# A change to a kernel

A Trainium2 kernel in raw Bass. Each change is traced through the code before it is run; then its result is given, and at the end why.

## The inputs

From the reference program:

~~~python
D_MODEL = 2048
BATCH = 1
SEQ = 256
DEPTH = 2
HEAD_DIM = 128
ATTN_WIDTH = D_MODEL // 2
N_Q_HEADS = ATTN_WIDTH // HEAD_DIM
N_KV_HEADS = max(1, N_Q_HEADS // 4)
GQA_GROUP = N_Q_HEADS // N_KV_HEADS
KV_WIDTH = N_KV_HEADS * HEAD_DIM
WINDOW = 128
BLOCK = 128
GMLP_WIDTH = D_MODEL - ATTN_WIDTH
GMLP_HEAD_DIM = 128
N_GMLP_HEADS = GMLP_WIDTH // GMLP_HEAD_DIM
CHUNK = 128
IN_WIDTH = ATTN_WIDTH + 2 * KV_WIDTH + 2 * GMLP_WIDTH
D_FF = 5632
CONV_WIDTH = 3
ROPE_THETA = 10000.0
EPS = 1e-6
MASK_VALUE = -1e30
DEPTH_2 = 1
ATTN_HEAD_DIM = 64
D_ATTN = D_MODEL // 2
N_ATTN_HEADS = D_ATTN // ATTN_HEAD_DIM
ROT_DIM = ATTN_HEAD_DIM // 4
ROPE_THETA_2 = 500000.0
DILATED_PATTERNS = ((128, 1), (512, 4), (2048, 16))
ATTN_BLOCK = 128
SSM_HEAD_DIM = 64
D_SSM = D_MODEL // 2
N_SSM_HEADS = D_SSM // SSM_HEAD_DIM
SSM_GROUPS = 4
SSM_STATE = 128
CONV_WIDTH_2 = 4
SSD_CHUNK = 128
D_CONV = D_SSM + 2 * SSM_GROUPS * SSM_STATE
DT_MIN = 1e-3
DT_MAX = 1e-1
D_MIX = D_ATTN + D_SSM
def setup_inputs(seed=0):
    out = dict(first_inputs(seed))
    for name, value in second_inputs(seed + 1).items():
        if name != "x":
            out[name + "_2"] = value
    return out
def setup_inputs(seed=0):
    import zlib
    import numpy as np
    out = dict(_drawn_inputs(seed))
    spreads = {}
    factors = {'q_norm_g': 7.435,
     'k_norm_g': 7.569,
     'sink': 8.0,
     'sgu_ln_g': 8.0,
     'sgu_ln_b': 8.0,
     'b_s': 6.525,
     'attn_out_g': 4.281,
     'sgu_out_g': 4.956,
     'norm2_g': 4.859,
     'conv_b': 8.0,
     'g_mix_2': 3.328,
     'g_q_2': 8.0,
     'g_k_2': 8.0,
     'g_attn_out_2': 6.392,
     'conv_b_2': 4.388,
     'd_skip_2': 18.049,
     'g_ssm_out_2': 6.296,
     'g_cross_2': 8.0,
     'g_mem_2': 8.0,
     'g_cq_2': 8.0,
     'g_ck_2': 8.0,
     'g_mlp_2': 12.584}
    for name, (base, spread) in spreads.items():
        noise = np.random.default_rng([zlib.crc32(name.encode()), seed]).standard_normal(out[name].shape)
        drawn = base * np.exp(spread * noise) if base else spread * noise
        out[name] = jnp.asarray(drawn.astype(out[name].dtype))
    for name, factor in factors.items():
        out[name] = (out[name] * factor).astype(out[name].dtype)
    return out
~~~

## The kernel

This version passes the check below. Parts that the changes do not touch are left out, as marked.

~~~python
import math
from contextlib import ExitStack, contextmanager
import numpy as np
import concourse.bass as bass
from concourse import mybir
F32 = mybir.dt.float32
F32R = mybir.dt.float32r
I32 = mybir.dt.int32
ALU = mybir.AluOpType
ACT = mybir.ActivationFunctionType
AX_X = mybir.AxisListType.X
P = 128
T = 256
TB = T // P
D = 2048
KC = D // P
# ... lines 17 to 19 left out
PIECE = KC * P
W_SLOTS = 4
# ... lines 22 to 45 left out
PIECES = P_FF2 + BLOCKS2 * (UP2 + DOWN)
# ... lines 47 to 53 left out
NK = 1373
# ... lines 55 to 73 left out
def build(nc, x, xT, weights, wdt, params1, params2, consts, consts1, w_s, b_s, mem, positions, out):
    ctx = ExitStack()
    with ctx:
        sem = lambda name: ctx.enter_context(nc.semaphore(name))
# ... lines 78 to 84 left out
        w_hi = fixed("w_hi", [W_SLOTS, PIECE], F32R)
        w_lo = fixed("w_lo", [W_SLOTS, PIECE], F32R)
        w_raw = at("w_raw", [W_SLOTS, PIECE], F32, place["at"] - 4 * W_SLOTS * PIECE)
        xs = fixed("x_stream", [TB, D])
# ... lines 89 to 105 left out
        cst = fixed("consts_sb", [NK])
# ... lines 107 to 173 left out
        ones = cst[:, K_ONES:K_ONES + P]
        ident = cst[:, K_ID:K_ID + P]
        rot2 = cst[:, K_ROT:K_ROT + P]
        logc = cst[:, K_LOGC:K_LOGC + 2 * T]
        tri = cst[:, K_TRI:K_TRI + 3 * P]
# ... lines 179 to 185 left out
            return ps[:, a:a + n // 2, :].rearrange("p b (c t) -> p (b c) t", t=T)
        raw_in = [sem(f"raw_in{s}") for s in range(W_SLOTS)]
        consts_in = sem("consts_in")
        positions_in = sem("positions_in")
        x_in = [sem(f"x_in{j}") for j in range(4)]
        prm_in = sem("prm_in")
        sgu_w_in = sem("sgu_w_in")
        mem_in = sem("mem_in")
        hi_done = sem("hi_done")
        w_ready = sem("w_ready")
        acc_done = sem("acc_done")
        acc_free = sem("acc_free")
        act_hi_done = sem("act_hi_done")
        act_ready = sem("act_ready")
# ... lines 200 to 206 stand in the diff
            sem(n) for n in ("x_turned", "x_squares", "x_ms", "x_root", "x_factors"))
        diag_ready, row_ready, row_copied = sem("diag_ready"), sem("row_ready"), sem("row_copied")
        up_copied, up_turned, relu_squared = sem("up_copied"), sem("up_turned"), sem("relu_squared")
        gates_summed = sem("gates_summed")
        gains_ready = sem("gains_ready")
        x_summed = sem("x_summed")
        sums_ready = sem("sums_ready")
        ms_ready = sem("ms_ready")
        root_ready = sem("root_ready")
        rows_ready = sem("rows_ready")
        spread_ready = sem("spread_ready")
        dve_step = sem("dve_step")
        act_step = sem("act_step")
        conv_base = sem("conv_base")
# ... lines 221 to 248 left out
        class Chain:
            def __init__(self, eng, semaphore):
                self.eng, self.sem, self.base, self.n = eng, semaphore, 0, 0
            def __call__(self, ins):
                self.n += 1
                ins.then_inc(self.sem, 1)
                self.eng.wait_ge(self.sem, self.base + self.n)
            @contextmanager
            def loop(self, count, per):
                base, n = self.base, self.n
                with self.eng.Fori(0, count) as i:
                    self.base, self.n = base + n + i * per, 0
                    yield i
                    assert self.n == per, (self.n, per)
                self.base, self.n = base, n + count * per
        block = ctx.enter_context(nc.Block())
        @block.sync
        def _(sp):
            x_parts = xT.rearrange("(c p) t -> p c t", p=P)
            half = PIECE // 2
            sp.dma_start(w_raw[:, 0, 0:half], weights[0, :, 0:half]).then_inc(half_in, 16)
            sp.dma_start(x_fm[:, 0:4], x_parts[:, 0:4]).then_inc(x_in[0], 16)
# ... lines 271 to 279 stand in the diff
                    sp.wait_ge(acc_done, W_SLOTS * i + (s + 1 - W_SLOTS))
                    sp.dma_start(w_raw[:, s], piece).then_inc(raw_in[s], 16)
            y = out.rearrange("(b p) d -> p b d", p=P)
            for j in range(DOWN):
                sp.wait_ge(added, S_END - DOWN + j + 1)
                cols = slice(512 * j, 512 * j + 512)
                sp.dma_start(y[:, :, cols], xs[:, :, cols]).then_inc(out_done, 16)
            sp.wait_ge(out_done, 16 * DOWN)
        @block.gpsimd
# ... lines 289 to 296 stand in the diff
            def add_squares(squared, summed, i, src, norm=None):
                if i == 0:
                    if norm is not None:
                        pool.wait_ge(sums_ready, norm + 1)
                    G.tensor_tensor(sqa[:], src, src, ALU.mult).then_inc(x_squared, 1)
                    pool.wait_ge(x_squared, squared + 1)
                    return
                G.tensor_tensor(sqt[:], src, src, ALU.mult).then_inc(x_squared, 1)
                pool.wait_ge(x_squared, squared + (i + 1))
                G.tensor_tensor(sqa[:], sqa[:], sqt[:], ALU.add).then_inc(x_summed, 1)
                pool.wait_ge(x_summed, summed + i)
            for i in range(7):
                pool.wait_ge(first_squares, (i + 1) // 2 + 1)
                if i:
# ... lines 311 to 316 stand in the diff
                pool.wait_ge(acc_free, W0 + 4)
                pool.dma_start(wst[:], w_s[l]).then_inc(sgu_w_in, 16)
                pool.wait_ge(bias_cleared, 1)
                pool.dma_start(bst[0:8, :], b_s[l]).then_inc(sgu_w_in, 16)
                pool.wait_ge(gains_ready, 2 * l + 2)
                pool.wait_ge(sums_ready, N0 + 2)
                for part, (c0, n) in enumerate(((K1, KV_HEADS), (Q1, HEADS))):
                    G.tensor_tensor(sqk1[:, c0:c0 + n], proj[:, c0:c0 + n],
                                    over(cos_g[:, 1 - part], n), ALU.mult).then_inc(qk_cos, 1)
                for i in range(3):
                    pool.wait_ge(gelu_done, 16 * l + 2 * i + 4)
                    if i:
                        pool.wait_ge(gates_summed, 3 * l + i)
                    G.tensor_tensor(sqa[:], sqa[:] if i else proj[:, G1:G1 + 2],
                                    proj[:, G1 + 2 * i + 2:G1 + 2 * i + 4], ALU.add).then_inc(gates_summed, 1)
# ... lines 332 to 346 left out
                G.tensor_tensor(dst[:], proj[:, c0:c0 + 8], over(cos_g2[:, 1 - part], 8), ALU.mult).then_inc(qk_cos, 1)
            for n in range(4):
                pool.wait_ge(heads_copied, LAYERS * 2 + n + 1)
                add_squares(SQ0, SU0, n, proj[:, Q2 + 2 * n:Q2 + 2 * n + 2], N0 - 1)
            pool.wait_ge(act_ready, KC + LAYERS * PREPS + KC)
            mem_parts = mem.rearrange("(c p) t -> p c t", p=P)
            for j in range(4):
                if j:
                    pool.wait_ge(mem_in, 16 * j)
                pool.dma_start(mem_sb[:, 4 * j:4 * j + 4], mem_parts[:, 4 * j:4 * j + 4]).then_inc(mem_in, 16)
            pool.wait_ge(mem_in, 64)
            for i in range(8):
                add_squares(SQ0 + 4, SU0 + 3, i, mem_sb[:, 2 * i:2 * i + 2], N0 + 2)
        @block.tensor
        def _(pe):
# ... lines 362 to 369 stand in the diff
                o = ps[:, s, 0:T]
                for c in chunks:
# ... lines 372 to 379 stand in the diff
                if chunks[-1] == KC - 1:
                    last.then_inc(acc_done, 1)
            def opening(p, w, ready, sums=None, turn=None):
                for s in range(3):
                    if sums is not None and s == 0:
                        pe.wait_ge(added, sums - 1)
                    elif sums is not None and s == 2:
                        turn()
                    wide(p + s, w + s, s, A_IN, ready if s == 0 else None, range(8))
                for part in range(8, KC, 4):
                    for s in range(3):
                        wide(p + s, w + s, s, A_IN, ready if s == 0 else None, range(part, part + 4))
            def factor_row(n):
                pe.wait_ge(diag_ready, n + 1)
                mm(ps[:, 7, 0:T], ones, tmp[:], start=True, stop=True).then_inc(row_ready, 1)
            def tokens(p, s, acts, c0, bank, first=True, last=True):
                pe.wait_ge(w_ready, p + 1)
                for b in range(TB):
                    o = ps[:, bank + b, :]
                    for c in range(4):
                        a_hi, a_lo = (a[:, c0 + c, b * P:(b + 1) * P] for a in acts)
                        hi, lo = w_hi[:, s, c * 512:(c + 1) * 512], w_lo[:, s, c * 512:(c + 1) * 512]
# ... lines 402 to 411 left out
            def x_quarter(j, sums, ready):
                pe.wait_ge(added, sums)
                pe.wait_ge(act_ready, ready)
                turned(4 + 2 * (j % 2), xs, j).then_inc(x_turned, 1)
# ... lines 416 to 432 left out
            def per_head(n, o, sq, chunks, per_row=1, base=K_SEL):
                pe.wait_ge(squares_ready, n)
                for c in range(chunks):
                    row = c // per_row
                    if base == K_SEL:
                        pick = cst[:, K_SEL + 15 - row:K_SEL + 31 - row]
                    else:
                        pick = cst[:, K_SEL2 + 30 - 2 * row:K_SEL2 + 62 - 2 * row]
                    last = mm(o, pick, sq[:, c], start=c == 0, stop=c == chunks - 1)
                last.then_inc(sums_ready, 1)
            def mixed(p, group, acts, ready=None):
                for q in range(2):
                    if ready is not None:
                        pe.wait_ge(act_ready, ready + 4 * q + 4)
                    tokens(p + q, (p + q) % W_SLOTS, acts, 4 * q, 2 * (group % 2), q == 0, q == 1)
# ... lines 448 to 465 left out
            def probs_T(n, bank, s):
                pe.wait_ge(probs_ready, n + 1)
                for kb in range(TB):
                    for i in range(4):
                        for b in range(TB):
                            o = (kb * 4 + i) * T + b * P
                            last = nc.tensor.transpose(
                                ps[:, bank + o // 512, o % 512:o % 512 + P],
                                s[:, i, b * T + kb * P:b * T + kb * P + P], ident)
                last.then_inc(probsT_ready, 1)
            M_IN = (mix_hi, mix_lo)
            for l in range(LAYERS):
                P0, N0, S0, A0, SU0 = l * LAYER_PIECES, l * NORMS + 1, l * 2, l * PREPS, l * SUMMED + 7
                W0, D0 = l * IN1, l * LAYER_SUMS + 1
# ... lines 480 to 486 stand in the diff
                    factor_row(0)
                wide(P0 + 3, W0 + 3, 3, A_IN)
# ... lines 489 to 494 stand in the diff
                            last = nc.tensor.transpose(ps[:, 4, (kb * 2 + h) * P:(kb * 2 + h + 1) * P],
                                                       proj[:, V1 + h, kb * P:(kb + 1) * P], ident)
                    last.then_inc(vT_ready, 1)
                    pe.wait_ge(gains_ready, 2 * l + 2)
                    mm(ps[:, 7, :], rot_g[:, 1], proj[:, K1:K1 + 2], start=True, stop=True).then_inc(qk_rotated, 1)
                    pe.wait_ge(squares_ready, S0 + 1)
                    for h in range(HEADS):
                        for b in range(TB):
                            last = mm(ps[:, 5, 2 * h + b:2 * h + b + 1], sqk1[:, Q1 + h, b * P:(b + 1) * P],
                                      ones[:, 0:1], start=True, stop=True)
                    last.then_inc(sums_ready, 1)
                    mm(ps[:, 6, :], ones, sqk1[:, K1:K1 + 2], start=True, stop=True).then_inc(sums_ready, 1)
                def rotated_queries():
                    pe.wait_ge(vt_copied, l + 1)
# ... lines 509 to 585 left out
                for j in range(4):
                    if j < 2:
                        pe.wait_ge(acc_free, W0 + 4 + IN1 - 2 + 2 * j)
# ... lines 589 to 594 left out
                for j in range(4):
# ... lines 596 to 599 left out
                    tokens(p, p % W_SLOTS, A_IN, 0, 2 * (j % 2), True, False)
# ... lines 601 to 607 left out
                    tokens(p + 1, (p + 1) % W_SLOTS, A_IN, 4, 2 * (j % 2), False, True)
                U0, H0, D1 = 2 * l * BLOCKS1, l * BLOCKS1, D0 + 8
                def turned_up(b, half):
                    pe.wait_ge(up_copied, U0 + 2 * b + half + 1)
                    turned(4 + 2 * half, (gr, ur)[half], 0).then_inc(up_turned, 1)
                def step(b, par, first=False):
                    p = F0 + UP1 + (b - 1) * (UP1 + DOWN)
                    for half in range(2):
                        pe.wait_ge(added, D1 + 4 * (b - 2) + 3 + half)
                        for q in range(4):
                            tokens(p + 4 * half + q, q, B_IN, 4 * q, 2 * half, q == 0, q == 3)
                            if half == 0 and q == 0 and first:
                                turned_up(b - 1, 1)
                            elif half == 1 and q == 0:
# ... lines 622 to 624 left out
                    for j in range(DOWN):
                        pe.wait_ge(added, D1 + 4 * (b - 1) + j - 1)
                        tokens(p + UP1 + j, j, (h_hi[:, 1 - par], h_lo[:, 1 - par]), 0, 2 * (j % 2))
# ... lines 628 to 630 left out
                for half in range(2):
                    pe.wait_ge(added, D1 - 1 + half)
                    for q in range(4):
                        if half == 0:
                            pe.wait_ge(act_ready, A0 + 2 * KC + 4 * q + 4)
                        tokens(F0 + 4 * half + q, q, B_IN, 4 * q, 2 * half, q == 0, q == 3)
                        if q == 0 and half == 0:
# ... lines 638 to 679 left out
            def query_key_sums2():
                pe.wait_ge(squares_ready, S0 + 1)
                for b in range(TB):
                    for c in range(8):
                        last = mm(ps[:, 6, b * HEADS2 + 2 * c:b * HEADS2 + 2 * c + 2], sq_q2[:, c, b * P:(b + 1) * P],
                                  cst[:, K_SEL2 + 30:K_SEL2 + 32], start=True, stop=True)
                last.then_inc(sums_ready, 1)
                per_head(S0 + 2, ps[0:32, 7, 0:T], sq_k2, 8, base=K_SEL2)
# ... lines 688 to 701 left out
            def values_transposed():
                pe.wait_ge(qk_roped, B0 + 2)
                pe.wait_ge(negmax_ready, B0 + 1)
                pe.wait_ge(acc_free, 4 + W_IN2 + XBC2)
# ... lines 706 to 711 left out
            def head_scores2(n):
                pe.wait_ge(qk_roped, B0 + 2)
                for i in reversed(range(4)):
                    h = 4 * n + i
                    half = slice(64 * (h % 2), 64 * (h % 2) + 64)
                    if i == 0 and n:
                        pe.wait_ge(heads_copied, B0 + n)
                    for b in range(TB):
                        last = mm(ps[:, 4 + i, b * T:(b + 1) * T], proj[half, Q2 + h // 2, b * P:(b + 1) * P],
                                  proj[half, K2 + h // 2], start=True, stop=True)
# ... lines 722 to 842 left out
            for j in range(4):
                if j < 2:
                    pe.wait_ge(acc_free, W_IN2 + 4 + IN2 - 2 + 2 * j)
# ... lines 846 to 898 left out
            pe.wait_ge(acc_free, 4 + W_END)
# ... lines 900 to 921 left out
            def step2(b, par, first=False):
# ... lines 923 to 928 left out
                for j in range(DOWN):
                    pe.wait_ge(added, S_FF2 + 4 * (b - 1) + j - 1)
                    tokens(p + UP2 + j, j, (h_hi[:, 1 - par], h_lo[:, 1 - par]), 0, 2 * (j % 2))
# ... lines 932 to 949 left out
        def _(act):
            A = nc.scalar.activation
            step = Chain(act, act_step)
            def split(p, s):
                act.wait_ge(raw_in[s], 4 * (p - s) + 16)
                A(w_hi[:, s], w_raw[:, s], ACT.Identity).then_inc(hi_done, 1)
            def rounded(dst, src, gain):
                return A(dst, src, ACT.Identity, scale=gain)
# ... lines 958 to 973 left out
            def softmax_scaled(n, s, buf):
                act.wait_ge(shares_ready, n + 1)
                for i in range(4):
                    for b in range(TB):
                        tile = s[:, i, b * T:(b + 1) * T]
                        last = A(tile, tile, ACT.Identity, scale=buf[:, 5, 2 * i + b:2 * i + b + 1])
                last.then_inc(probs_ready, 1)
            def copy_probs(n, bank, dst):
                act.wait_ge(probsT_ready, n + 1)
                A(dst[:], psb(bank, 8), ACT.Identity).then_inc(probsT_copied, 1)
            def copy_heads(n, bank, dst, chunks):
                act.wait_ge(heads_ready, n + 1)
                A(dst, psb(bank, chunks), ACT.Identity).then_inc(heads_copied, 1)
            def x_squared(n, j, sums):
                act.wait_ge(added, sums)
                for b in range(TB):
# ... lines 990 to 992 left out
                    A(x_sq, xs[:, b, 512 * j:512 * j + 512], ACT.Square, accum_out=sst[:, b, j:j + 1]).then_inc(x_squares, 1)
            def x_hi(n, j, dst, gains):
                act.wait_ge(x_turned, n + j + 1)
                for c in range(4):
                    src = ps[:, 4 + 2 * (j % 2) + c // 2, c % 2 * T:(c % 2 + 1) * T]
                    rounded(dst[:, 4 * j + c], src, gains(4 * j + c)).then_inc(act_hi_done, 1)
            def x_root_of(n):
                act.wait_ge(x_ms, n + 1)
                A(tk[:, 1, 0:2], tk[:, 0, 0:2], ACT.Sqrt).then_inc(x_root, 1)
            half = PIECE // 2
            act.wait_ge(half_in, 16)
            A(w_hi[:, 0, 0:half], w_raw[:, 0, 0:half], ACT.Identity).then_inc(half_hi, 1)
            act.wait_ge(gains_in, 16)
            for j in range(4):
                act.wait_ge(x_in[j], 16)
                prep(act_hi, x_fm, range(4 * j, 4 * j + 4), lambda c: prm1[:, C_N1 + c:C_N1 + c + 1])
# ... lines 1009 to 1018 stand in the diff
                P0, N0, A0, M0 = l * LAYER_PIECES, l * NORMS + 1, l * PREPS, l * NP1
                W0, D0, X0 = l * IN1, l * LAYER_SUMS + 1, 8 * l
                g1 = lambda col, n=1: prm1[:, M0 + col:M0 + col + n]
                next_gain = lambda c: prm1[:, (l + 1) * NP1 + C_N1 + c:(l + 1) * NP1 + C_N1 + c + 1]
                if l == 0:
                    tick(P0, 0)
# ... lines 1025 to 1030 stand in the diff
                    act.wait_ge(acc_free, W0 + m + 5)
                    A(proj[:, m], proj[:, m], ACT.Gelu_apprx_tanh).then_inc(gelu_done, 1)
                def query_key_squares():
                    act.wait_ge(acc_free, W0 + 4 + G1)
                    A(sqk1[:], proj[:, Q1:Q1 + 10], ACT.Square).then_inc(squares_ready, 1)
                    root_of(N0, dst=qf[:, 1], src=qf[:, 0])
                    root_of(N0 + 1, dst=kf[:, 1], src=kf[:, 0])
                def gate_squares():
                    act.wait_ge(centered, l + 1)
                    act.wait_ge(probsT_ready, 2 * l + 1)
                    A(sqg[:], proj[:, G1:G1 + 8], ACT.Square).then_inc(squares_ready, 1)
                def gate_affine():
                    act.wait_ge(vn_scaled, l + 1)
                    for c in range(8):
                        v = proj[:, G1 + c]
                        last = A(v, v, ACT.Identity, scale=g1(C_LNG + c), bias=g1(C_LNB + c))
# ... lines 1047 to 1052 left out
                def copy_gate():
                    act.wait_ge(vnT_ready, l + 1)
                    A(vnt[:].rearrange("p a h t -> p (a h) t"), ps[:, 4:8, :].rearrange("p b (c t) -> p (b c) t", t=P),
                      ACT.Identity).then_inc(vnt_copied, 1)
# ... lines 1057 to 1109 left out
                col = lambda b, c, half, t: prm1[:, bass.ds(M0 + C_CONV + b * 32 + (2 * c + half) * 4 + t, 1)]
                def copy(b, half, p):
                    act.wait_ge(acc_done, p)
                    for t in range(TB):
                        last = A((gr, ur)[half][:, t], ps[:, 2 * half + t, :], ACT.Identity, scale=r_x[:, t:t + 1])
                    last.then_inc(up_copied, 1)
                def base(b, half):
                    act.wait_ge(up_turned, U0 + 2 * b + half + 1)
                    for c in range(4):
                        last = A((ga, ua)[half][:, c], ps[:, 4 + 2 * half + c // 2, c % 2 * T:(c % 2 + 1) * T], ACT.Identity,
                                 scale=col(b, c, half, 1), bias=col(b, c, half, 3))
                        if c % 2:
                            last.then_inc(conv_base, 1)
# ... lines 1123 to 1125 left out
                def hidden_hi(b, par):
                    act.wait_ge(h_ready, H0 + b + 1)
                    A(h_hi[:, par], hm[:], ACT.Identity).then_inc(h_hi_done, 1)
                def up(p, b, par, first=False):
                    for k in range(UP1):
                        tick(p + k, k % 4)
                        if first and k == 1:
                            base(b - 1, 1)
                        elif k == (2 if first else 0):
                            hidden_hi(b - 1, 1 - par)
                        elif k == 3:
                            copy(b, 0, p + 4)
                        elif k == 5:
                            base(b, 0)
                        elif k == 6:
                            silu(b)
                        elif k == 7:
                            copy(b, 1, p + 8)
                def step1(b, par, first=False, last=False):
# ... lines 1145 to 1155 stand in the diff
                x_hi(X0, 3, actb_hi, ffn_gain)
                x_root_of(2 * l)
                tick(F0 + 2, 2)
                tick(F0 + 3, 3)
                act.wait_ge(x_factors, 2 * l + 1)
                copy(0, 0, F0 + 4)
                for k in range(4, UP1):
                    tick(F0 + k, k % 4)
                    if k == 5:
                        base(0, 0)
                    elif k == 6:
                        silu(0)
                copy(0, 1, F0 + 8)
                step1(1, 1, True)
                with act.Fori(0, (BLOCKS1 - 3) // 2) as i:
# ... lines 1171 to 1191 left out
            def query_key_squares2():
                act.wait_ge(acc_free, 4 + W_IN2 + V2)
# ... lines 1194 to 1198 left out
            def conv_last_tap(c):
                act.wait_ge(acc_free, W_IN2 + XBC2 + c + 5)
                if c >= 2:
                    act.wait_ge(cv_silu, c - 1)
                A(cv[:, c % 2], proj[:, XBC2 + c], ACT.Identity, scale=e(E_CONV + 5 * c + 3),
# ... lines 1204 to 1207 left out
            def silu_z(c):
                act.wait_ge(acc_free, W_IN2 + Z2 + c + 5)
# ... lines 1210 to 1288 left out
            A(wdt_hi[:, 0:256], wdt_sb[:], ACT.Identity)
            A(wdt_hi[:, 256:], wdt_sb[:, 0:112], ACT.Identity).then_inc(wdt_hi_done, 1)
# ... lines 1291 to 1336 left out
            act.wait_ge(acc_free, 4 + W_CQ)
# ... lines 1338 to 1343 left out
            act.wait_ge(acc_free, 4 + W_CV)
# ... lines 1345 to 1353 left out
            A(act_hi[:, 0:4], psb(4, 4), ACT.Identity).then_inc(co_hi_done, 1)
# ... lines 1355 to 1371 left out
            def hidden2(b, par):
# ... lines 1373 to 1376 left out
                A(h_hi[:, par], hm[:], ACT.Identity).then_inc(h_hi_done, 1)
            def step2(b, par, first=False):
                p = P_FF2 + UP2 + (b - 1) * (UP2 + DOWN)
                for k in range(UP2 + DOWN):
                    tick(p + k, k % 4)
                    if first and k == 1:
                        hidden2(b - 1, 1 - par)
                    elif k == 3:
                        copy2(b, p + 4, 4)
                    elif k == 5:
                        hidden2(b, par)
# ... lines 1388 to 1395 left out
            for p in range(PIECES - AHEAD, PIECES):
                split(p, p % W_SLOTS)
        @block.vector
        def _(dve):
            V = nc.vector
            tt, stt, ts = V.tensor_tensor, V.scalar_tensor_tensor, V.tensor_scalar
            step = Chain(dve, dve_step)
            hi_of = lambda ap: ap.bitcast(F32)
            def split(p, s):
                dve.wait_ge(hi_done, p + 1)
                tt(w_lo[:, s], w_raw[:, s], hi_of(w_hi[:, s]), ALU.subtract).then_inc(w_ready, 1)
            def inverse_root(k, o, y, dim, rows=slice(0, P), bufs=(ms, root, tmp)):
# ... lines 1408 to 1413 left out
                step(tt(tmp[rows], tmp[rows], ms[rows], ALU.mult))
                return stt(y[rows], tmp[rows], 1.5, y[rows], ALU.add, ALU.mult)
            def prep(k0, dst, src, cols, gains):
                for i, c in enumerate(cols):
                    dve.wait_ge(act_hi_done, k0 + i + 1)
                    stt(dst[1][:, c], src(c), gains(c), hi_of(dst[0][:, c]), ALU.mult, ALU.subtract).then_inc(act_ready, 1)
            A_IN, B_IN = (act_hi, act_lo), (actb_hi, actb_lo)
            def x_lo(k0, j, dst, gains):
                for c in range(4):
# ... lines 1423 to 1426 left out
                    stt(dst[1][:, m], src, gains(m), hi_of(dst[0][:, m]), ALU.mult, ALU.subtract).then_inc(act_ready, 1)
# ... lines 1428 to 1431 left out
            def x_inverse(n):
# ... lines 1433 to 1435 left out
                step(tt(tk[:, 2, 0:2], tk[:, 2, 0:2], tk[:, 0, 0:2], ALU.mult))
# ... lines 1437 to 1450 left out
            def evac_scaled(p, s, dst, factors=rstd):
                dve.wait_ge(acc_done, p + 1)
                tt(dst, ps[:, s, 0:T], factors, ALU.mult).then_inc(acc_free, 1)
            def add_scaled(p, j, r):
                dve.wait_ge(acc_done, p + 1)
                for b in range(TB):
                    dst = xs[:, b, 512 * j:512 * j + 512]
                    last = stt(dst, ps[:, 2 * (j % 2) + b, :], r[:, b:b + 1], dst, ALU.mult, ALU.add)
                last.then_inc(added, 1)
            def add_plain(p, j):
                dve.wait_ge(acc_done, p + 1)
                dst, bank = xs[:, :, 512 * j:512 * j + 512], 2 * (j % 2)
                tt(dst, dst, ps[:, bank:bank + 2, :], ALU.add).then_inc(added, 1)
            def softmax_max(n, bank, s, buf, factors, mask=None, sink=None):
# ... lines 1465 to 1475 left out
                if sink is not None:
                    two = sink[:, :, None].to_broadcast([P, 4, TB])
                    m = buf[:, 4].rearrange("p (h b) -> p h b", b=TB)
                    step(tt(m, m, two, ALU.max))
                    tt(buf[:, 2].rearrange("p (h b) -> p h b", b=TB), two, m, ALU.subtract)
                ts(buf[:, 0], buf[:, 4], -1.0, None, ALU.mult).then_inc(negmax_ready, 1)
            def softmax_norm(n, buf, sink=False):
                dve.wait_ge(exps_ready, n + 1)
                if sink:
                    step(tt(buf[:, 1], buf[:, 1], buf[:, 3], ALU.add))
                V.reciprocal(buf[:, 5], buf[:, 1]).then_inc(shares_ready, 1)
            def roped(c0, n, sin, cos_half, bank, part):
# ... lines 1488 to 1490 left out
                step(tt(q, psb(bank, n), over(sin, n), ALU.mult))
                tt(q, q, cos_half, ALU.add).then_inc(qk_roped, 1)
            def tick(p, s):
                split(p + AHEAD, (s + AHEAD) % W_SLOTS)
            for bank in range(4):
                V.memset(soft[:, 0, bank, 0:1], 0.0).then_inc(acc_free, 1)
            V.memset(soft[:, 1, 0, 0:1], 0.0).then_inc(added, 1)
            V.memset(bst[:], 0.0).then_inc(bias_cleared, 1)
            half = PIECE // 2
            dve.wait_ge(half_hi, 1)
            tt(w_lo[:, 0, 0:half], w_raw[:, 0, 0:half], hi_of(w_hi[:, 0, 0:half]), ALU.subtract).then_inc(half_ready, 1)
            dve.wait_ge(gains_in, 16)
            for j in range(4):
                dve.wait_ge(x_in[j], 16)
                if j == 1:
# ... lines 1506 to 1513 stand in the diff
                g1 = lambda col, n=1: prm1[:, M0 + col:M0 + col + n]
                next_gain = lambda c: prm1[:, (l + 1) * NP1 + C_N1 + c:(l + 1) * NP1 + C_N1 + c + 1]
                if l == 0:
# ... lines 1517 to 1523 stand in the diff
                for s in range(4):
# ... lines 1525 to 1530 stand in the diff
                for m in range(4, G1):
                    evac_scaled(P0 + m, m % 4, proj[:, m])
                    tick(P0 + m, m % 4)
                sin1 = cst1[:, J_SIN:J_SIN + T]
                def keys():
                    dve.wait_ge(vT_ready, l + 1)
                    V.tensor_copy(vt1[:].rearrange("p a b t -> p (a b t)"), ps[:, 4, :]).then_inc(vt_copied, 1)
                    dve.wait_ge(qk_rotated, 2 * l + 1)
                    tt(k_sin[:], psb(7, 2), over(sin1, 2), ALU.mult).then_inc(keys_out, 1)
                    step(inverse_root(N0, ps[:, 5, 0:HEADS * TB], qf[:, 3], P, bufs=(qf[:, 0], qf[:, 1], qf[:, 2])))
                    step(ts(qf[:, 3], qf[:, 3], P ** -0.5, None, ALU.mult))
                    step(inverse_root(N0 + 1, ps[:, 6, :], kf[:, 3], P, bufs=(kf[:, 0], kf[:, 1], kf[:, 2])))
                    k = proj[:, K1:K1 + 2]
                    dve.wait_ge(qk_cos, 2 * l + 1)
                    dve.wait_ge(keys_out, l + 1)
                    step(tt(k, k_sin[:], sqk1[:, K1:K1 + 2], ALU.add))
                    tt(k, k, kf[:, 3].rearrange("p (h t) -> p h t", t=T), ALU.mult).then_inc(qk_roped, 1)
# ... lines 1548 to 1557 left out
                def scale_gate():
                    step(inverse_root(N0 + 2, ps[:, 6, 0:T], nrm, 1024))
                    tt(gv, gv, over(nrm, 8), ALU.mult).then_inc(vn_scaled, 1)
# ... lines 1561 to 1563 left out
                def attention_lo(cs):
                    for c in cs:
                        dve.wait_ge(act_hi_done, A0 + KC + c + 1)
                        stt(mix_lo[:, c], proj[:, Q1 + c], g1(C_AG + c), hi_of(mix_hi[:, c]), ALU.mult,
                            ALU.subtract).then_inc(act_ready, 1)
                def gated_values(a, b):
# ... lines 1570 to 1572 left out
                    tt(u, u, psb(4, 8)[:, a:b], ALU.mult).then_inc(gated, 1)
# ... lines 1574 to 1612 left out
                for m in range(1, KC):
                    if m % 2:
                        dve.wait_ge(x_tokens_in, 16)
# ... lines 1616 to 1622 left out
                col = lambda b, c, half, t: prm1[:, bass.ds(M0 + C_CONV + b * 32 + (2 * c + half) * 4 + t, 1)]
                def taps(b, half, t):
                    dst, bank = (ga, ua)[half], 4 + 2 * half
                    src = lambda c: ps[:, bank + c // 2, c % 2 * T + t:c % 2 * T + t + T - 1]
                    for c in range(4):
                        if t == 0 and c % 2 == 0:
                            dve.wait_ge(conv_base, 2 * U0 + 4 * b + 2 * half + c // 2 + 1)
                        out = dst[:, c, 1 - t:T - t]
                        last = stt(out, src(c), col(b, c, half, 2 * t), out, ALU.mult, ALU.add)
                    if t == 0:
                        step(last)
                    else:
                        last.then_inc(conv_done, 1)
                def gated_hidden(b):
                    dve.wait_ge(conv_done, U0 + 2 * b + 2)
                    dve.wait_ge(silu_done, H0 + b + 1)
                    tt(hm[:], gs[:], ua[:], ALU.mult).then_inc(h_ready, 1)
                def hidden_lo(b, par):
                    dve.wait_ge(h_hi_done, H0 + b + 1)
                    tt(h_lo[:, par], hm[:], hi_of(h_hi[:, par]), ALU.subtract).then_inc(h_split, 1)
                def step1(b, par, first=False, last=False):
                    p = F0 + UP1 + (b - 1) * (UP1 + DOWN)
                    for k in range(UP1):
                        tick(p + k, k % 4)
                        if first and k == 1:
                            taps(b - 1, 1, 0)
                            taps(b - 1, 1, 1)
                            gated_hidden(b - 1)
                        elif k == (2 if first else 1):
                            hidden_lo(b - 1, 1 - par)
                        elif k == 5:
# ... lines 1654 to 1669 stand in the diff
                x_lo(A0 + 2 * KC, 3, B_IN, ffn_gain)
                x_inverse(2 * l)
                for k in range(2, UP1):
                    tick(F0 + k, k % 4)
                    if k == 5:
                        taps(0, 0, 0)
                        taps(0, 0, 1)
                step1(1, 1, True)
                with step.loop((BLOCKS1 - 3) // 2, 4) as i:
                    step1(2 * i + 2, 0)
                    step1(2 * i + 3, 1)
                step1(BLOCKS1 - 1, 0, last=True)
                P2 = P0 + LAYER_PIECES
                for j in range(4):
                    add_plain(P2 - 4 + j, j)
# ... lines 1685 to 1697 left out
            tt(wdt_lo[:, 0:256], wdt_sb[:], hi_of(wdt_hi[:, 0:256]), ALU.subtract)
            tt(wdt_lo[:, 256:], wdt_sb[:, 0:112], hi_of(wdt_hi[:, 256:]), ALU.subtract).then_inc(wdt_ready, 1)
# ... lines 1700 to 1702 left out
            def rotation_tables():
# ... lines 1704 to 1715 left out
                step(tt(ang[:, 2], ang[:, 2], ang[:, 3], ALU.subtract))
# ... lines 1717 to 1721 left out
            def biased_steps():
                dve.wait_ge(dt_sums, 1)
                step(tt(dtf[r16], ps[r16, 6, 0:T], rstd[r16], ALU.mult))
# ... lines 1725 to 1746 left out
            def keys_scaled():
                dve.wait_ge(spread_ready, 1)
                k = proj[:, K2:K2 + 8]
                tt(k, k, psb(4, 8), ALU.mult).then_inc(qk_normed, 1)
# ... lines 1751 to 1765 left out
            def attention_lo2(cs):
                for c in cs:
                    dve.wait_ge(act_hi_done, A0 + KC + c + 1)
                    stt(mix_lo[:, c], proj[:, Q2 + c], e(E_AG + c), hi_of(mix_hi[:, c]), ALU.mult,
                        ALU.subtract).then_inc(act_ready, 1)
            def masked_products():
                dve.wait_ge(cb_ready, 1)
                tt(cbm[:], ps[:, 4:8, 0:3 * P], over(tri, 4), ALU.mult).then_inc(cbm_ready, 1)
            def scaled_inputs():
                dve.wait_ge(xT_ready, 1)
                dve.wait_ge(dtt_copied, 1)
                tt(xdt[:].rearrange("p a (h d) -> p (a h) d", d=64), ps[:, 4:8, :].rearrange("p b (h d) -> p (b h) d", d=64),
# ... lines 1778 to 1790 left out
            def masked(g):
                dve.wait_ge(decay_done, g + 1)
                dve.wait_ge(cbm_ready, 1)
                tt(dec[:, g % 2], dec[:, g % 2], over(cbm[:, g], 4), ALU.mult).then_inc(decay_masked, 1)
# ... lines 1795 to 1878 left out
            def times_z(cols, groups):
                dve.wait_ge(skipped, groups)
                dve.wait_ge(z_silu, cols.stop)
                tt(y[:, cols], y[:, cols], proj[:, Z2:Z2 + 8][:, cols], ALU.mult).then_inc(y_done, 1)
# ... lines 1883 to 1894 left out
            for g in range(SSM_GROUPS):
                y2 = y[:, 2 * g:2 * g + 2]
                tt(y2, y2, over(psb(6, 4)[:, g], 2), ALU.mult).then_inc(mixed_ready, 1)
# ... lines 1898 to 1927 left out
            tt(gains, e(E_CQG), e(E_CKG), ALU.mult).then_inc(gains_ready, 1)
# ... lines 1929 to 1957 left out
            tt(act_lo[:, 0:4], psb(4, 4), hi_of(act_hi[:, 0:4]), ALU.subtract).then_inc(co_ready, 1)
# ... lines 1959 to 1971 left out
            def hidden_lo2(b, par):
                dve.wait_ge(h_hi_done, H0 + b + 1)
                tt(h_lo[:, par], hm[:], hi_of(h_hi[:, par]), ALU.subtract).then_inc(h_split, 1)
            def step2(b, par, first=False):
                p = P_FF2 + UP2 + (b - 1) * (UP2 + DOWN)
                for k in range(UP2):
                    tick(p + k, k)
                    if first and k == 1:
                        hidden_lo2(b - 1, 1 - par)
                for k in range(DOWN):
                    add_plain(p + UP2 + k, k)
                    tick(p + UP2 + k, k)
                    if k == 2:
                        hidden_lo2(b, par)
# ... lines 1986 to 2020 left out
def constants():
# ... lines 2022 to 2050 left out
    consts = np.concatenate([np.ones((P, P), f), eye, rot2, logc, tri, sel, sel2], axis=1)
    consts1 = np.concatenate([rot1, mask1, cos1, sin1], axis=1)
    assert consts.shape[1] == NK and consts1.shape[1] == NJ
    return consts, consts1, freq
def kernel(**inputs):
# ... lines 2056 to 2058 left out
    consts, consts1, freq = constants()
    weights = np.empty((PIECES, P, PIECE), np.float32)
    at = 0
    def put(pieces):
        nonlocal at
        pieces = pieces.reshape(-1, P, PIECE)
        weights[at:at + len(pieces)] = pieces
# ... lines 2066 to 2091 left out
    for l in range(LAYERS):
        taps = np.concatenate([a["conv_w"][l], a["conv_b"][l][None]])
        taps = taps.reshape(4, 2, BLOCKS1, 4, P).transpose(4, 2, 3, 1, 0).reshape(P, -1)
        layers += [columns(a["norm1_g"][l]), columns(a["q_norm_g"][l]), columns(a["k_norm_g"][l]),
                   repeated(a["sink"][l]), columns(a["sgu_ln_g"][l]), columns(a["sgu_ln_b"][l]),
                   columns(a["attn_out_g"][l]), columns(a["sgu_out_g"][l]), columns(a["norm2_g"][l]), taps]
    params1 = np.concatenate(layers + [columns(a["g_mix_2"][0])], axis=1)
    two = lambda v: np.tile(columns(v)[:, 0:1] if v.size == P else v.reshape(-1, 1), (P // v.size, 1))
    taps = np.concatenate([a["conv_w_2"][0], a["conv_b_2"][0][None]]).reshape(5, 16, P).transpose(2, 1, 0).reshape(P, -1)
    params2 = np.concatenate([
        columns(a["g_mix_2"][0]), two(a["g_q_2"][0]), two(a["g_k_2"][0]), columns(a["g_attn_out_2"][0]),
        columns(a["g_ssm_out_2"][0]), columns(a["g_cross_2"][0]), columns(a["g_mem_2"][0]),
        two(a["g_cq_2"][0]), two(a["g_ck_2"][0]), columns(a["g_mlp_2"][0]), taps,
        columns(np.repeat(a["d_skip_2"][0], 64)), padded(a["dt_bias_2"][0]), padded(a["a_log_2"][0]), freq], axis=1)
    assert params1.shape[1] == LAYERS * NP1 + KC and params2.shape[1] == NP2
    arrays = {
        "x": a["x"][0], "xT": a["x"][0].T, "weights": weights, "wdt": wdt, "params1": params1, "params2": params2,
        "consts": consts, "consts1": consts1, "w_s": a["w_s"].transpose(0, 3, 1, 2),
# ... lines 2110 to 2118 left out
~~~

## The check

Each version is built for the chip and then run in the instruction-level simulator with its race detector on. The run must end, and the outputs must be finite and agree with the reference within bounds. A version can fail by a data race, a semaphore race, a deadlock, NaN or inf, wrong values, a read of memory that it has not written, or a refusal by the build. The simulator fills memory that was never written with NaN and refuses most reads of bytes that still belong to an earlier tile.

## Change 1, to the kernel above

~~~diff
--- before.py
+++ after.py
@@ -200,7 +200,8 @@
         squares_ready = sem("squares_ready")
         x_squared = sem("x_squared")
         x_tokens_in, wdt_in, wdt_hi_done, wdt_ready = (sem(n) for n in ("x_tokens_in", "wdt_in", "wdt_hi_done", "wdt_ready"))
-        first_squares, gains_in, bias_cleared = sem("first_squares"), sem("gains_in"), sem("bias_cleared")
+        first_squares, gains_in, bias_cleared, ones_in = (
+            sem(n) for n in ("first_squares", "gains_in", "bias_cleared", "ones_in"))
         half_in, half_hi, half_ready = sem("half_in"), sem("half_hi"), sem("half_ready")
         added = sem("added")
         x_turned, x_squares, x_ms, x_root, x_factors = (
@@ -271,9 +272,10 @@
             sp.dma_start(w_raw[:, 0, half:], weights[0, :, half:]).then_inc(raw_in[0], 16)
             for j in range(1, 4):
                 sp.dma_start(x_fm[:, 4 * j:4 * j + 4], x_parts[:, 4 * j:4 * j + 4]).then_inc(x_in[j], 16)
-            for s in range(1, W_SLOTS):
+            sp.dma_start(w_raw[:, 1, 0:half], weights[1, :, 0:half]).then_inc(half_in, 16)
+            sp.dma_start(w_raw[:, 1, half:], weights[1, :, half:]).then_inc(raw_in[1], 16)
+            for s in range(2, W_SLOTS):
                 sp.dma_start(w_raw[:, s], weights[s]).then_inc(raw_in[s], 16)
-            sp.dma_start(xs[:], x.rearrange("(b p) d -> p b d", p=P)).then_inc(x_tokens_in, 16)
             with sp.Fori(1, PIECES // W_SLOTS) as i:
                 for s in range(W_SLOTS):
                     piece = weights[sp.snap(W_SLOTS * i + s)]
@@ -289,8 +291,9 @@
         def _(pool):
             pool.dma_start(prm1[:, 0:KC], params1[:, 0:KC]).then_inc(gains_in, 16)
             pool.wait_ge(x_in[3], 16)
+            pool.dma_start(cst[:], consts).then_inc(ones_in, 16)
+            pool.wait_ge(raw_in[3], 16)
             pool.dma_start(prm1[:, KC:], params1[:, KC:]).then_inc(prm_in, 16)
-            pool.dma_start(cst[:], consts).then_inc(consts_in, 16)
             pool.dma_start(cst1[:], consts1).then_inc(consts_in, 16)
             pool.dma_start(prm2[:, 0:NP2], params2).then_inc(consts_in, 16)
             G = nc.gpsimd
@@ -311,6 +314,8 @@
                     pool.wait_ge(x_summed, i)
                 G.tensor_tensor(sqa[:], sqa[:] if i else sq_x[:, 0:2], sq_x[:, 2 * i + 2:2 * i + 4],
                                 ALU.add).then_inc(x_summed, 1)
+            pool.wait_ge(acc_free, 4 + 2)
+            pool.dma_start(xs[:], x.rearrange("(b p) d -> p b d", p=P)).then_inc(x_tokens_in, 16)
             for l in range(LAYERS):
                 W0, N0, SQ0, SU0 = l * IN1, l * NORMS + 1, l * SQUARED, l * SUMMED + 7
                 pool.wait_ge(added, l * LAYER_SUMS + 1)
@@ -362,8 +367,8 @@
             mm = nc.tensor.matmul
             A_IN, B_IN = (act_hi, act_lo), (actb_hi, actb_lo)
             def wide(p, w, s, acts, ready=None, chunks=range(KC)):
-                if p == 0:
-                    pe.wait_ge(half_ready, 1)
+                if p < 2:
+                    pe.wait_ge(half_ready, p + 1)
                 else:
                     pe.wait_ge(w_ready, p + 1)
                 pe.wait_ge(acc_free, w + 1)
@@ -372,8 +377,8 @@
                     hi, lo = w_hi[:, s, c * P:(c + 1) * P], w_lo[:, s, c * P:(c + 1) * P]
                     if ready is not None:
                         pe.wait_ge(act_ready, ready + c + 1)
-                    if p == 0 and c == KC // 2:
-                        pe.wait_ge(w_ready, 1)
+                    if p < 2 and c == KC // 2:
+                        pe.wait_ge(w_ready, p + 1)
                     mm(o, hi, acts[0][:, c], start=c == 0, stop=False)
                     mm(o, hi, acts[1][:, c], start=False, stop=False)
                     last = mm(o, lo, acts[0][:, c], start=False, stop=c == KC - 1)
@@ -480,7 +485,7 @@
                 if l == 0:
                     for s in range(3):
                         wide(P0 + s, W0 + s, s, A_IN, A0 if s == 0 else None)
-                    pe.wait_ge(consts_in, 3 * 16)
+                    pe.wait_ge(ones_in, 16)
                     total_pairs(7, SU0)
                 else:
                     opening(P0, W0, A0, D0, lambda: x_quarter(3, D0, A0 + 8))
@@ -489,6 +494,7 @@
                 for m in range(4, G1):
                     wide(P0 + m, W0 + m, m % 4, A_IN)
                 def query_key_sums():
+                    pe.wait_ge(consts_in, 2 * 16)
                     pe.wait_ge(acc_free, W0 + 4 + G1)
                     for kb in range(TB):
                         for h in range(KV_HEADS):
@@ -1009,10 +1015,12 @@
                 if j == 0:
                     act.wait_ge(raw_in[0], 16)
                     A(w_hi[:, 0, half:], w_raw[:, 0, half:], ACT.Identity).then_inc(hi_done, 1)
-            split(1, 1)
+            act.wait_ge(half_in, 32)
+            A(w_hi[:, 1, 0:half], w_raw[:, 1, 0:half], ACT.Identity).then_inc(half_hi, 1)
+            act.wait_ge(raw_in[1], 16)
+            A(w_hi[:, 1, half:], w_raw[:, 1, half:], ACT.Identity).then_inc(hi_done, 1)
             for j in range(4):
                 A(sq_x[:, 4 * j:4 * j + 4], x_fm[:, 4 * j:4 * j + 4], ACT.Square).then_inc(first_squares, 1)
-            act.wait_ge(prm_in, 16)
             def tick(p, s):
                 split(p + AHEAD, (s + AHEAD) % W_SLOTS)
             for l in range(LAYERS):
@@ -1025,6 +1033,7 @@
                     tick(P0 + 1, 1)
                     tick(P0 + 2, 2)
                     root_of(0)
+                    act.wait_ge(prm_in, 16)
                 for m in range(2 if l else 3, G1):
                     tick(P0 + m, m % 4)
                 def gelu(m):
@@ -1145,11 +1154,13 @@
                     p = F0 + UP1 + (b - 1) * (UP1 + DOWN)
                     up(p, b, par, first)
                     for k in range(DOWN):
+                        if last and k == 1:
+                            base(b, 1)
                         tick(p + UP1 + k, k)
-                        if k == 1:
+                        if last and k == 1:
+                            hidden_hi(b, par)
+                        elif k == 1:
                             base(b, 1)
-                        elif last and k == 2:
-                            hidden_hi(b, par)
                 tick(F0, 0)
                 x_squared(2 * l, 3, D1)
                 tick(F0 + 1, 1)
@@ -1506,8 +1517,10 @@
                     dve.wait_ge(hi_done, 1)
                     tt(w_lo[:, 0, half:], w_raw[:, 0, half:], hi_of(w_hi[:, 0, half:]), ALU.subtract).then_inc(w_ready, 1)
                 prep(4 * j, A_IN, lambda c: x_fm[:, c], range(4 * j, 4 * j + 4), lambda c: prm1[:, C_N1 + c:C_N1 + c + 1])
-            split(1, 1)
-            dve.wait_ge(consts_in, 3 * 16)
+            dve.wait_ge(half_hi, 2)
+            tt(w_lo[:, 1, 0:half], w_raw[:, 1, 0:half], hi_of(w_hi[:, 1, 0:half]), ALU.subtract).then_inc(half_ready, 1)
+            dve.wait_ge(hi_done, 2)
+            tt(w_lo[:, 1, half:], w_raw[:, 1, half:], hi_of(w_hi[:, 1, half:]), ALU.subtract).then_inc(w_ready, 1)
             for l in range(LAYERS):
                 P0, N0, A0, M0 = l * LAYER_PIECES, l * NORMS + 1, l * PREPS, l * NP1
                 W0, D0 = l * IN1, l * LAYER_SUMS + 1
@@ -1517,7 +1530,6 @@
                     tick(P0, 0)
                     tick(P0 + 1, 1)
                     tick(P0 + 2, 2)
-                    dve.wait_ge(prm_in, 16)
                     step(inverse_root(0, ps[:, 7, 0:T], rstd, D))
                 else:
                     x_row(0, rstd)
@@ -1525,6 +1537,8 @@
                     evac_scaled(P0 + s, s, proj[:, s])
                     if s >= (2 if l else 3):
                         tick(P0 + s, s)
+                dve.wait_ge(prm_in, 16)
+                dve.wait_ge(consts_in, 2 * 16)
                 for part, col in enumerate((C_QG, C_KG)):
                     ts(rot_g[:, part], rot1, g1(col), None, ALU.mult)
                     ts(cos_g[:, part], cst1[:, J_COS:J_COS + T], g1(col), None, ALU.mult).then_inc(gains_ready, 1)
@@ -1654,16 +1668,20 @@
                             taps(b, 0, 0)
                             taps(b, 0, 1)
                     for k in range(DOWN):
+                        if last and k == 1:
+                            taps(b, 1, 0)
+                            taps(b, 1, 1)
+                            gated_hidden(b)
                         add_plain(p + UP1 + k, k)
                         tick(p + UP1 + k, k)
-                        if k == 1:
+                        if last and k == 1:
+                            hidden_lo(b, par)
+                        elif not last and k == 1:
                             taps(b, 1, 0)
-                        if k == (1 if last else 2):
+                        elif not last and k == 2:
                             taps(b, 1, 1)
-                        if k == (2 if last else 3):
+                        elif not last and k == 3:
                             gated_hidden(b)
-                        if last and k == 3:
-                            hidden_lo(b, par)
                 tick(F0, 0)
                 tick(F0 + 1, 1)
                 x_mean(2 * l)
~~~

### Trace

1. Hunks in order.
 - Semaphores: `ones_in` is added.
 - SP: piece 1 is loaded as two halves, the first on `half_in` (+16), the second on `raw_in[1]`. The load of `xs` leaves this queue.
 - Pool start: `cst` now signals `ones_in`. A wait on `raw_in[3]` precedes the rest of `prm1`. `consts_in` now counts two DMAs.
 - Pool, after the squares: the `xs` load follows `acc_free >= 6`.
 - PE `wide`: `half_ready` and `w_ready` are used for p = 0 and 1.
 - PE: `consts_in >= 48` becomes `ones_in >= 16`; `query_key_sums` gets `consts_in >= 32`.
 - ACT: piece 1 is split in halves; the `prm_in` wait moves behind `root_of(0)`.
 - ACT `step1`: in the last block `base` and `hidden_hi` move earlier.
 - DVE: piece 1 is split in halves; the `prm_in` and `consts_in` waits move behind the first evacuations.
 - DVE `step1`: in the last block taps, `gated_hidden` and `hidden_lo` move earlier.

2. `half_in`, producers. SP issues `sp.dma_start(w_raw[:, 0, 0:half], ...).then_inc(half_in, 16)`, then the first `x_fm` quarter, the second half of piece 0, three more quarters, and then `sp.dma_start(w_raw[:, 1, 0:half], ...).then_inc(half_in, 16)`. No `sp.wait_ge` stands between the two. The changed hunk abuts the printed lines at both ends, so no hidden line is there. Both DMAs can be in flight at once.

3. `half_in`, consumers. ACT does `act.wait_ge(half_in, 16)` and reads `w_raw[:, 0, 0:half]`; later it does `act.wait_ge(half_in, 32)` and reads slot 1. Does 16 prove that the first DMA landed? The Trainium skill's page "DMA: Bandwidth & Descriptors" says that each participating SDMA engine posts its own +1, that completion is not FIFO per issuing engine, and that two in-flight DMAs sharing a semaphore can fill the earlier count with the later one's increments. For example, 15 increments from the first and one from the second make 16 while one engine's share of slot 0 is missing. Both span 128 partitions, so each gives sixteen separate increments.

4. Can something order them indirectly? For the second `half_in` DMA to be issued only after the ACT wait passed, SP would have to wait on something downstream of ACT. SP's first wait is `sp.wait_ge(acc_done, ...)` inside `Fori`, after both. Queue order does not help, since issue order is not completion order. The 32 wait is sound, as it takes every increment of both. The 16 wait is not: different increments can meet it. Before the change `half_in` is incremented once in the printed code, so the fault is new.

5. Contrast with other shared semaphores. `mem_in` has four DMAs, and Pool does `pool.wait_ge(mem_in, 16 * j)` before issuing each later one. `out_done` is waited only at `16 * DOWN`. `consts_in` is now waited at `2 * 16`, the whole total of its two DMAs. `raw_in[1]` gets its initial 16 from the second half alone, and its refill comes after an `acc_done` wait. Only `half_in` has an intermediate value with both DMAs outstanding.

6. `half_hi`, `half_ready`, `hi_done`, `w_ready` for piece 1. ACT increments `half_hi` to 1, then 2, in order; DVE waits 1, then 2. DVE raises `half_ready` to 1 and 2; PE waits `p + 1`. `hi_done` goes 1, 2 and `w_ready` goes 1, 2. At c = 8 PE waits `w_ready >= 2` for p = 1. These increments come from one compute engine each, and the counts agree.

7. `cst` reads. `ones_in >= 16` stands on PE before `total_pairs(7, SU0)`. DVE's first evacuation takes `rstd` from `ps[:, 7]`, which PE produced after that wait. `rot1` and `cst1` are read by DVE after its new `prm_in >= 16` and `consts_in >= 32`. The evacuations before it need neither table.

8. `xs` load. `pool.wait_ge(acc_free, 4 + 2)` needs four opening increments and two evacuations. The evacuations need `x_summed` 7, whose adds Pool has issued before this wait, so there is no cycle. Consumers wait on `x_tokens_in` at 16, which has a single DMA. Whether `xs` aliases anything is decided in left-out lines.

9. ACT `prm_in`. The norm parameters are read after `root_of(0)` and its new wait; `prep` reads only `prm1[:, 0:KC]`, covered by `gains_in`. Pool's `raw_in[3] >= 16` is met by an initial load that depends on nobody, so this cannot block.

10. Last block of `step1`. Initial splits 0 and 1 followed by `tick(P0, 0)` point to AHEAD = 2. ACT's `base(b, 1)` now precedes the split of piece p + UP1 + 3, while pieces up to p + UP1 + 2 are split by then. PE down-projection j = 2 waits on the add of k = 0, which DVE still does before its taps. The place of PE's `turned_up` for that half is left out; at j up to 2 there is no cycle. DVE order stays taps, hidden, then `hidden_lo`, against ACT's base, tick, `hidden_hi`; ACT's tick needs only `raw_in`, whose SP refill waits on an earlier `acc_done`. Nothing printed shows a hang.

11. Weighing. The unordered increments on `half_in` arise at the very start and do not depend on hidden lines. A race detector should report the `half_in >= 16` wait as one that either DMA can satisfy. The resulting early read of slot 0 is a consequence of the same fault, so the semaphore race is the expected first failure, ahead of any unproven matter in the last block.

Verdict before the run: it fails with a semaphore race (chance of passing: 6 in 100).

### Result

The version failed with a semaphore race.

~~~text
SemaphoreRace: Activation (I-13149) waits for semaphore $129 half_in >= 16, which can be met by SP (I-127) (incremented it to 16) and also by SP (I-133) (incremented it to 32): on hardware the wait may pass after either.
~~~

## Trying a fix

Steps 2 to 4 found this fault. I-13149 is the Activation wait `half_in >= 16` on $129; I-127 and I-133 are the two SP half loads, whose increments lead to 16 and 32. The second load needs its own semaphore, waited at 16, which keeps the early issue.

~~~diff
--- before.py
+++ after.py
@@ -204,4 +204,5 @@
             sem(n) for n in ("first_squares", "gains_in", "bias_cleared", "ones_in"))
         half_in, half_hi, half_ready = sem("half_in"), sem("half_hi"), sem("half_ready")
+        half_in_1 = sem("half_in_1")
         added = sem("added")
         x_turned, x_squares, x_ms, x_root, x_factors = (
@@ -273,5 +274,5 @@
             for j in range(1, 4):
                 sp.dma_start(x_fm[:, 4 * j:4 * j + 4], x_parts[:, 4 * j:4 * j + 4]).then_inc(x_in[j], 16)
-            sp.dma_start(w_raw[:, 1, 0:half], weights[1, :, 0:half]).then_inc(half_in, 16)
+            sp.dma_start(w_raw[:, 1, 0:half], weights[1, :, 0:half]).then_inc(half_in_1, 16)
             sp.dma_start(w_raw[:, 1, half:], weights[1, :, half:]).then_inc(raw_in[1], 16)
             for s in range(2, W_SLOTS):
@@ -1016,5 +1017,5 @@
                     act.wait_ge(raw_in[0], 16)
                     A(w_hi[:, 0, half:], w_raw[:, 0, half:], ACT.Identity).then_inc(hi_done, 1)
-            act.wait_ge(half_in, 32)
+            act.wait_ge(half_in_1, 16)
             A(w_hi[:, 1, 0:half], w_raw[:, 1, 0:half], ACT.Identity).then_inc(half_hi, 1)
             act.wait_ge(raw_in[1], 16)
~~~

Each half load now has a semaphore with one DMA and one wait at its full count, so neither wait can be met by the other load. The cost is one more semaphore against the 256 on the core, of which some are reserved; $129 suggests room, but the total is not printed. A second fault may have been hidden: the moved `xs` load and the reordered last block of `step1` rest partly on left-out lines. The printed counts agree, so passing is likely. Chance of passing: 82 in 100.

The patched version passed the check.

The run confirms that a semaphore of its own for the first half of piece 1 clears the race, and the check found no second fault behind it; the patched version was not run on a chip. The patch cures the fault and adds no wait. It gives up nothing of the change. The other hunks passed together; none was tested alone. The printed lines show no other place to mend.

## Why change 1 failed

For a wait for at least a count that counts a DMA's increments, an increment that it did not count is safe only when it is ordered after the wait or after the increments that the wait counted. Two DMAs in flight on one semaphore give neither order, as the Trainium skill's page "DMA: Bandwidth & Descriptors" has it. In the kernel before change 1, piece 1 was loaded whole on `raw_in[1]`, which kept `half_in` to one DMA in the printed code.

By that page a chip could be harmed too: ACT could round bytes that have not landed. How often was not measured.

The trace in hindsight. The verdict before the run was right. Steps 2 to 4 decided it, and they hold: two unordered SP DMAs on `half_in`, and a wait at 16 that either can meet. The patched version keeps the moved `cst`, `xs`, `prm_in` and last-block code and passes, which settles the doubts of steps 8 and 10 for the simulator only. Step 8 left aliasing of `xs` open and step 10 left the place of `turned_up` open, both on lines not printed. Step 5's "Only `half_in`" reaches further than the printed lines: `sgu_w_in` also takes two DMAs per layer, and its waits are not printed.

To carry over. When a change adds a second DMA to a semaphore that already has a consumer, check every wait at an intermediate value: unless the second DMA's increments are ordered after that wait, or after the increments that the wait counts, add such an order, raise the wait to the whole total of both DMAs, or give the second DMA its own semaphore.
